# A change to a kernel

A Trainium2 kernel in Tile for eight cores. Each change is traced through the code before it is run; then its result is given, and at the end why.

## The inputs

From the reference program:

~~~python
D_MODEL = 1024
BATCH = 1
SEQ = 256
DEPTH = 2
N_ATTN = (DEPTH + 1) // 2
N_LRU = DEPTH // 2
N_DENSE = (DEPTH + 1) // 2
N_MOE = DEPTH // 2
N_HEADS = 8
HEAD_DIM = D_MODEL // N_HEADS // 2
V_DIM = 2 * HEAD_DIM
Q_BLOCK = 128
SCALE = HEAD_DIM ** -0.5
NEG_INF = -1e30
NUM_BUCKETS = 32
MAX_EXACT = NUM_BUCKETS // 2
MAX_DISTANCE = 128
D_RNN = 1280
N_LRU_BLOCKS = 10
LRU_BLOCK = D_RNN // N_LRU_BLOCKS
CONV_WIDTH = 4
LRU_C = 8.0
D_FF = 2816
N_EXPERTS = 8
TOP_K = 2
D_FF_EXPERT = 3584
NORM_EPS = 1e-6
SUBLN_EPS = 1e-5
kernel_name = "hybrid_diffattn_rglru_moe"
~~~

The reference program's inputs, by name, type and shape, before any split over the cores:

~~~text
x: bfloat16 [1, 256, 1024]
norm_mix: bfloat16 [2, 1024]
norm_ffn: bfloat16 [2, 1024]
norm_final: bfloat16 [1024]
rel_bias: bfloat16 [32, 8]
attn_w_qkv: bfloat16 [1, 1024, 3072]
attn_w_o: bfloat16 [1, 1024, 1024]
attn_lambda_q1: bfloat16 [1, 64]
attn_lambda_k1: bfloat16 [1, 64]
attn_lambda_q2: bfloat16 [1, 64]
attn_lambda_k2: bfloat16 [1, 64]
attn_subln: bfloat16 [1, 128]
lru_w_in: bfloat16 [1, 1024, 2560]
lru_conv_w: bfloat16 [1, 4, 1280]
lru_conv_b: bfloat16 [1, 1280]
lru_gate_a_w: bfloat16 [1, 10, 128, 128]
lru_gate_a_b: bfloat16 [1, 1280]
lru_gate_x_w: bfloat16 [1, 10, 128, 128]
lru_gate_x_b: bfloat16 [1, 1280]
lru_lambda: bfloat16 [1, 1280]
lru_w_out: bfloat16 [1, 1280, 1024]
ffn_w_gate: bfloat16 [1, 1024, 2816]
ffn_w_up: bfloat16 [1, 1024, 2816]
ffn_w_down: bfloat16 [1, 2816, 1024]
moe_router: bfloat16 [1, 1024, 8]
moe_w_gate: bfloat16 [1, 8, 1024, 3584]
moe_w_up: bfloat16 [1, 8, 1024, 3584]
moe_w_down: bfloat16 [1, 8, 3584, 1024]
~~~

## The kernel

This version passes the check below. Parts that the changes do not touch are left out, as marked.

~~~python
import math
import ml_dtypes
import numpy as np
import concourse.bass as bass
from concourse import mybir
f32 = mybir.dt.float32
f16 = mybir.dt.float16
bf = mybir.dt.bfloat16
i32 = mybir.dt.int32
u32 = mybir.dt.uint32
AF = mybir.ActivationFunctionType
ALU = mybir.AluOpType
AX = mybir.AxisListType
ET = mybir.EngineType
ALL = [list(range(8))]
DEPTH = 3
W8 = ("core_a", "core_b", "hbm")
PAIR = ("core_a", "core_b")
AG = "R p f -> S p R f"
def input_shard_spec():
    return {
        "rel_bias": (None, W8),
        "norm_ffn": (None, W8),
        "norm_final": (W8,),
        "attn_w_o": (None, None, W8),
        "ffn_w_gate": (None, None, W8),
        "ffn_w_up": (None, None, W8),
        "ffn_w_down": (None, W8, None),
        "lru_w_out": (None, None, W8),
        "moe_router": (None, W8, None),
        "moe_w_gate": (None, None, None, PAIR),
        "moe_w_up": (None, None, None, PAIR),
        "moe_w_down": (None, None, PAIR, None),
    }
def _bucket_onehot():
    m = np.arange(384)
    n = 255 - m
    nn = np.maximum(n, 0)
    nf = np.maximum(nn, 1).astype(np.float32)
    large = 16 + (np.log(nf / np.float32(16)) / np.float32(math.log(8.0)) * np.float32(16)).astype(np.int32)
    large = np.minimum(large, 31)
    b = np.where(n < 0, 32, np.where(nn < 16, nn, large))
    oh = np.zeros((33, 384), ml_dtypes.bfloat16)
    oh[b, m] = 1.0
    return oh
def _gather(tc, pairs):
    with tc.collective(replica_groups=ALL, shared_outs=[e for e, _ in pairs], sems=len(pairs)) as cc:
        sems = cc.sems
        incs = [cc.remote_dma_broadcast_einops(e, m, remote_sem=s, repeat=AG) for (e, m), s in zip(pairs, sems)]
        for (e, _), s, i in zip(pairs, sems, incs):
            cc.wait_inc(s, i, acquire=[e])
def _alltoall(tc, pairs):
    with tc.collective(replica_groups=ALL, shared_outs=[e for e, _ in pairs], sems=len(pairs)) as cc:
        sems = cc.sems
        incs = [cc.remote_dma_broadcast_einops(e, m, remote_sem=s, rearrange="R p S f -> S p R f") for (e, m), s in zip(pairs, sems)]
        for (e, _), s, i in zip(pairs, sems, incs):
            cc.wait_inc(s, i, acquire=[e])
def kernel(tc, ins, outs, tap=None):
    with tc.manual_schedule(engines={ET.PE, ET.Activation, ET.DVE, ET.SP, ET.Pool}):
        _body(tc, ins, outs, tap)
def _body(tc, ins, outs, tap):
    nc = tc.nc
    S, V, A, T, G = nc.sync, nc.vector, nc.scalar, nc.tensor, nc.gpsimd
    out = outs[0]
    def stt(o, i0, sc, i1, op0, op1, **k):
        return V.scalar_tensor_tensor(out=o, in0=i0, scalar=sc, in1=i1, op0=op0, op1=op1, **k)
    def dump(pool, ap, n):
        ob = pool.tile([128, n], bf, name="ob")
        V.tensor_copy(ob[:], ap)
        S.dma_start(out=out[0:128, 0:n], in_=ob[:])
    NT = [4 if l % 2 == 0 else 3 for l in range(8)]
    wgm, wum, wdm = {}, {}, {}
    DEP = mybir.DependencyInfo(mybir.DependencyClass.Sync, mybir.DependencyReason.DATA)
    issued = []
    def bulk(o, i, gate=None):
        d = S.dma_start(out=o, in_=i)
        if gate is not None:
            tc.add_manual_dep(d.ins, gate.ins.name, DEP, reason="behind an exchange")
        if len(issued) >= DEPTH:
            tc.add_manual_dep(d.ins, issued[-DEPTH].ins.name, DEP, reason="shallow queue")
        issued.append(d)
    pending = []
    def pump(n, gate=None):
        for j in range(min(n, len(pending))):
            bulk(*pending.pop(0), gate=gate if j < DEPTH else None)
    def load_expert(pool, l):
        e = par_s + l if l % 2 == 0 else l - par_s
        st = par_s * 3 if l % 2 == 0 else par_s * 4
        n = NT[l] * 128
        g = 0 if l == 7 else l
        wgm[l] = pool.tile([128, 8, n], bf, name="wgm%d" % l, tag="wgm%d" % g)
        wum[l] = pool.tile([128, 8, n], bf, name="wum%d" % l, tag="wum%d" % g)
        wdm[l] = pool.tile([128, NT[l], 1024], bf, name="wdm%d" % l, tag="wdm%d" % g)
        for w, nm in ((wgm, "moe_w_gate"), (wum, "moe_w_up")):
            src = ins[nm][0, bass.ds(e, 1), :, bass.ds(st * 128, n)].rearrange("e (k p) f -> p (e k) f", p=128)
            for q in range(2):
                pending.append((w[l][:, 4 * q:4 * q + 4, :], src[:, 4 * q:4 * q + 4, :]))
        src = ins["moe_w_down"][0, bass.ds(e, 1), bass.ds(st * 128, n), :].rearrange("e (k p) f -> p (e k) f", p=128)
        for q in range(0, NT[l], 2):
            w = min(2, NT[l] - q)
            pending.append((wdm[l][:, q:q + w, :], src[:, q:q + w, :]))
    with tc.sbuf_pool(name="keep", bufs=1) as keep, tc.psum_pool(name="jp", bufs=1) as jp:
        wz = keep.tile([128, 512], bf, name="wz")
        V.memset(wz[:], 0.0)
        jk = jp.tile([128, 512], f32, name="jk")
        def warm(n):
            for _ in range(n):
                T.matmul(jk[:], lhsT=wz[:, 0:128], rhs=wz[:], start=True, stop=True)
        NEARLY = 5
        with tc.sbuf_pool(name="pre", bufs=1) as pre:
            idf = keep.tile([128, 128], f32, name="idf")
            G.memset(idf[:], 1.0)
            G.affine_select(out=idf[:], in_=idf[:], pattern=[[-1, 128]], compare_op=ALU.is_equal, fill=0.0, base=0, channel_multiplier=1)
            rbv = pre.tile([33, 1], bf, name="rbv")
            V.memset(rbv[32:33, :], -1e30)
            onef = keep.tile([128, 128], f32, name="onef")
            V.memset(onef[:], 1.0)
            oneb = keep.tile([128, 128], bf, name="oneb")
            V.memset(oneb[:], 1.0)
            n05 = keep.tile([128, 2], f32, name="n05")
            V.memset(n05[:], -0.5)
            idb = keep.tile([128, 128], bf, name="idb")
            V.tensor_copy(idb[:], idf[:])
            idh = keep.tile([128, 128], f16, name="idh")
            V.tensor_copy(idh[:], idf[:])
            io = keep.tile([128, 512], f16, name="io")
            G.iota(io[:], pattern=[[1, 512]], base=0, channel_multiplier=0, allow_small_or_imprecise_dtypes=True)
            iof = keep.tile([128, 8], f32, name="iof")
            G.iota(iof[:], pattern=[[1, 8]], base=0, channel_multiplier=0, allow_small_or_imprecise_dtypes=True)
            tri = keep.tile([128, 128], bf, name="tri")
            G.memset(tri[:], 1.0)
            G.affine_select(out=tri[:], in_=tri[:], pattern=[[1, 128]], compare_op=ALU.is_gt, fill=0.0, base=0, channel_multiplier=-1)
            ohd = nc.inline_tensor(_bucket_onehot())
            oh = pre.tile([33, 384], bf, name="oh")
            x_sb = keep.tile([128, 2, 1024], bf, name="x_sb", tag="x3all")
            rows0 = pre.tile([8, 128], bf, name="rows0")
# ... lines 137 to 147 left out
            wqkv = pre.tile([128, 8, 3, 128], bf, name="wqkv")
# ... lines 149 to 151 left out
            rows = pre.tile([20, 128], bf, name="rows")
            lam4 = pre.tile([1, 4, 64], bf, name="lam4")
# ... lines 154 to 158 left out
            cols0 = pre.tile([128, 8], f32, name="cols0")
            cols = keep.tile([128, 20], f32, name="cols")
            x1T = pre.tile([128, 256], f32, name="x1T")
            x2T = pre.tile([128, 256], f32, name="x2T")
            oT_all = pre.tile([128, 8, 256], f16, name="oT_all", tag="xa")
            xall_f = pre.tile([128, 8, 256], f16, name="xall_f", tag="xb")
            sall_f = pre.tile([128, 8, 2], f32, name="sall_f")
            sall_l = pre.tile([128, 8, 2], f32, name="sall_l")
            dgc = pre.tile([128, 2, 4, 128], f16, name="dgc")
            xpad = pre.tile([128, 2, 260], f16, name="xpad")
            norm_at = {}
            def finish_norm(pool, sall, tag):
                s2 = pool.tile([128, 2], f32, name="s2_" + tag)
                norm_at[tag] = V.tensor_reduce(out=s2[:], in_=sall.rearrange("p r h -> p h r"), axis=AX.X, op=ALU.add)
                V.tensor_scalar(out=s2[:], in0=s2[:], scalar1=1.0 / 1024, scalar2=1e-6, op0=ALU.mult, op1=ALU.add)
                r = pool.tile([128, 2], f32, name="r_" + tag)
                G.tensor_tensor(out=r[:], in0=s2[:], in1=n05[:], op=ALU.pow)
                return r
            def spread(pool, ps, r, tag):
                d = pool.tile([128, 2, 128], f32, name="d_" + tag)
                for h in range(2):
                    V.tensor_scalar_mul(d[:, h, :], idf[:], r[:, h:h + 1])
                for h in range(2):
                    T.matmul(ps[:, h * 128:(h + 1) * 128], lhsT=onef[:], rhs=d[:, h, :], start=True, stop=True)
            tl = keep.tile([128, 2], f32, name="tl")
            def preload(func):
                A.activation(tl[:, 0:1], onef[:, 0:1], func)
            def sumsq(pool, ps, xT, tag):
                sq = pool.tile([128, 256], bf, name="sq_" + tag)
                A.activation(sq[:], xT, AF.Square)
                for h in range(2):
                    T.matmul(ps[:, h:h + 1], lhsT=sq[:, h * 128:h * 128 + 128], rhs=oneb[:, 0:1], start=True, stop=True)
                st = pool.tile([128, 2], f32, name="st_" + tag)
                norm_at["st_" + tag] = V.tensor_copy(st[:], ps[:, 0:2])
                return st
            with tc.psum_pool(name="ps0", bufs=1) as ps0, tc.sbuf_pool(name="at", bufs=1) as at:
                warm(5)
                gp = ps0.tile([1, 384], f32, name="gp", tag="m")
                T.matmul(gp[:], lhsT=rbv[:], rhs=oh[:], start=True, stop=True)
                gb = at.tile([1, 384], bf, name="gb")
                V.tensor_copy(gb[:], gp[:])
                bias = at.tile([128, 384], bf, name="bias")
# ... lines 201 to 204 left out
                par_t = keep.tile([128, 1], f32, name="par_t")
                par = par_t[:]
                wo = pre.tile([128, 8, 128], bf, name="wo")
                bulk(wo[:], ins["attn_w_o"][0].rearrange("(k p) f -> p k f", p=128))
                wgu = [keep.tile([128, 8, 384], bf, name="wgu%d" % j, tag=("wgm5", "wum5")[j]) for j in range(2)]
# ... lines 210 to 212 left out
                wd = keep.tile([128, 3, 1024], bf, name="wd", tag="wdm5")
                bulk(wd[:, 0:2, :], ins["ffn_w_down"][0, 0:256, :].rearrange("(t p) f -> p t f", p=128))
                bulk(wd[0:96, 2, :], ins["ffn_w_down"][0, 256:352, :])
                win = pre.tile([128, 8, 4, 128], bf, name="win")
# ... lines 217 to 219 left out
                gxw = pre.tile([128, 2, 2, 128], bf, name="gxw")
                bulk(gxw[:, :, 0, :], ins["lru_gate_a_w"][0, bass.ds(blk0, 2)].rearrange("b p f -> p b f"))
                bulk(gxw[:, :, 1, :], ins["lru_gate_x_w"][0, bass.ds(blk0, 2)].rearrange("b p f -> p b f"))
                wout = pre.tile([128, 10, 128], bf, name="wout")
                bulk(wout[:], ins["lru_w_out"][0].rearrange("(k p) f -> p k f", p=128))
                gf1 = keep.tile([128, 128], bf, name="gf1")
                S.dma_start(out=gf1[:], in_=ins["norm_ffn"][1:2, :].to_broadcast([128, 128]))
                gfo = keep.tile([128, 128], bf, name="gfo")
                S.dma_start(out=gfo[:], in_=ins["norm_final"][:].unsqueeze(0).to_broadcast([128, 128]))
                S.dma_start(out=par, in_=pti[bass.ds(par_s, 1), :].to_broadcast([128, 1]))
                rt = pre.tile([128, 8], bf, name="rt")
# ... lines 231 to 233 left out
                ss = at.tile([128, 2], f32, name="ss")
                junk = at.tile([128, 2, 1024], bf, name="junk")
                pc = ps0.tile([128, 8], bf, name="pc", tag="m")
# ... lines 237 to 240 left out
                xT_ps = [ps0.tile([128, 4, 256], bf, name="xT_ps%d" % i) for i in range(2)]
                xgT = at.tile([128, 8, 256], f16, name="xgT")
# ... lines 243 to 246 left out
                t0 = at.tile([128, 2], f32, name="t0")
                V.tensor_scalar(out=t0[:], in0=ss[:], scalar1=1.0 / 1024, scalar2=1e-6, op0=ALU.mult, op1=ALU.add)
                r0 = at.tile([128, 2], f32, name="r0")
# ... lines 250 to 259 left out
                q_ps = [ps0.tile([128, 256], f32, name="q_ps%d" % t) for t in range(2)]
                qT = at.tile([128, 2, 256], f16, name="qT")
                for k in range(8):
                    T.matmul(q_ps[0][:], lhsT=wqkv[:, k, 0, :], rhs=xgT[:, k, :], start=k == 0, stop=k == 7)
                rB = ps0.tile([128, 256], f32, name="rB", tag="xT_ps0")
                spread(at, rB, r0, "a")
                lp = at.tile([1, 2, 64], f32, name="lp")
                V.tensor_tensor(out=lp[:], in0=lam4[:, 0::2, :], in1=lam4[:, 1::2, :], op=ALU.mult)
                ls = at.tile([1, 2], f32, name="ls")
                V.tensor_reduce(out=ls[:], in_=lp[:], axis=AX.X, op=ALU.add)
                le = at.tile([1, 2], f32, name="le")
                A.activation(le[:], ls[:], AF.Exp)
                rBs = at.tile([128, 256], f32, name="rBs")
# ... lines 273 to 277 left out
                v_ps = ps0.tile([128, 2, 128], f32, name="v_ps", tag="xT_ps1")
                v = at.tile([128, 2, 128], f16, name="v")
                for k in range(8):
                    T.matmul(v_ps[:, 0, :], lhsT=xgT[:, k, 0:128], rhs=wqkv[:, k, 2, :], start=k == 0, stop=k == 7)
                RNG = [(0, 128), (128, 384)]
                sc = ps0.tile([128, 2, 512], f32, name="sc")
# ... lines 284 to 290 left out
                nl = at.tile([1, 1], f32, name="nl")
                stt(nl[:], le[:, 1:2], -0.2, le[:, 0:1], ALU.add, ALU.subtract)
                nl_ps = ps0.tile([128, 1], f32, name="nl_ps", tag="m")
                T.matmul(nl_ps[:], lhsT=onef[0:1, :], rhs=nl[:], start=True, stop=True)
                nlb = at.tile([128, 1], f32, name="nlb")
                for k in range(8):
                    T.matmul(v_ps[:, 1, :], lhsT=xgT[:, k, 128:256], rhs=wqkv[:, k, 2, :], start=k == 0, stop=k == 7)
                mx = [at.tile([128, 2], f32, name="mx%d" % i) for i in range(2)]
                sm = [at.tile([128, 2], f32, name="sm%d" % i) for i in range(2)]
                p_sb = [at.tile([128, 2, hi - lo], f16, name="p_sb%d" % lo) for lo, hi in RNG]
                oT = at.tile([128, 256], f16, name="oT")
# ... lines 302 to 309 left out
                pc1 = ps0.tile([128, 20], bf, name="pc1", tag="m")
# ... lines 311 to 313 left out
                BL = [[0], [0, 1]]
                a_sb = [at.tile([128, 128 * (1 + q)], f16, name="a_sb%d" % q) for q in range(2)]
                aT = [at.tile([128, 1 + q, 128], f16, name="aT%d" % q) for q in range(2)]
                on = [at.tile([128, 128], f16, name="on%d" % q) for q in range(2)]
                oj = [at.tile([128, 128], f32, name="oj%d" % q) for q in range(2)]
                tmp = [{nm: at.tile([128, 1], f32, name="t_%s%d" % (nm, q)) for nm in ("rs", "cf", "e0", "so", "to", "ro")} for q in range(2)]
                warm(2)
                def mix(q):
                    s0, t_ = sm[q][:, 0:1], tmp[q]
                    V.reciprocal(t_["rs"][:], sm[q][:, 1:2])
                    stt(t_["cf"][:], s0, nlb[:], t_["rs"][:], ALU.mult, ALU.mult)
                    stt(a_sb[q][:], p_sb[q][:, 1, :], t_["cf"][:], p_sb[q][:, 0, :], ALU.mult, ALU.add)
                    stt(t_["e0"][:], s0, 1e-5 / 0.64, s0, ALU.mult, ALU.mult)
                    for b_ in BL[q]:
                        T.transpose(aT_ps[q][:, b_, :], a_sb[q][:, b_ * 128:b_ * 128 + 128], idh[:])
                def weigh(q):
                    V.tensor_copy(aT[q][:], aT_ps[q][:])
                    for b_ in BL[q]:
                        T.matmul(o_ps[q][:], lhsT=aT[q][:, b_, :], rhs=v[:, b_, :], start=b_ == 0, stop=b_ == q)
                    A.activation(oj[q][:], o_ps[q][:], AF.Square, accum_out=tmp[q]["so"][:])
                def root(q):
                    stt(tmp[q]["to"][:], tmp[q]["so"][:], 1.0 / 128 / 0.64, tmp[q]["e0"][:], ALU.mult, ALU.add)
                    G.tensor_tensor(out=tmp[q]["ro"][:], in0=tmp[q]["to"][:], in1=n05[:, 0:1], op=ALU.pow)
                def scaled(q):
                    V.tensor_scalar_mul(on[q][:], o_ps[q][:], tmp[q]["ro"][:])
                    T.transpose(oT_ps[q][:], on[q][:], idh[:])
                def put(q):
                    return V.tensor_scalar_mul(oT[:, q * 128:q * 128 + 128], oT_ps[q][:], cols[:, 3:4])
                V.tensor_copy(cols[:], pc1[:])
                aT_ps = [ps0.tile([128, 1 + q, 128], f16, name="aT_ps%d" % q, tag=("q_ps0", "m")[q]) for q in range(2)]
                o_ps = [ps0.tile([128, 128], f32, name="o_ps%d" % q, tag=("q_ps1", "xT_ps1")[q]) for q in range(2)]
                mix(0)
                weigh(0)
                oT_ps = [ps0.tile([128, 128], f16, name="oT_ps%d" % q, tag=("xT_ps0", "q_ps0")[q]) for q in range(2)]
                mix(1)
                root(0)
                weigh(1)
                warm(3)
                scaled(0)
                root(1)
                put(0)
                warm(2)
                scaled(1)
                oT_at = put(1)
                _gather(tc, [(oT_all[:], oT[:])])
                pump(1, oT_at)
                xo_ps = ps0.tile([128, 256], bf, name="xo_ps", tag="m")
                for h in range(2):
                    T.transpose(xo_ps[:, h * 128:(h + 1) * 128], x_sb[:, h, bass.ds(own, 128)], idb[:])
                warm(10)
                xoT = at.tile([128, 256], f32, name="xoT")
                V.tensor_copy(xoT[:], xo_ps[:])
                xoTg = at.tile([128, 256], f32, name="xoTg")
                V.tensor_scalar_mul(xoTg[:], xoT[:], cols[:, 1:2])
                spl = pre.tile([128, 2], f32, name="spl")
                t2 = pre.tile([128, 2], f32, name="t2")
# ... lines 370 to 377 left out
                hb = pre.tile([128, 4], f32, name="hb")
                V.tensor_scalar_mul(hb[:], cols[:, 4:8], 0.5)
                rtg = pre.tile([128, 16], f32, name="rtg")
                x1_ps = ps0.tile([128, 256], f32, name="x1_ps", tag="xT_ps0")
                for k in range(8):
                    T.matmul(x1_ps[:], lhsT=wo[:, k, :], rhs=oT_all[:, k, :], start=k == 0, stop=k == 7)
                xg1 = pre.tile([128, 256], f16, name="xg1")
# ... lines 385 to 388 left out
                sp_ps = ps0.tile([128, 2], f32, name="sp_ps", tag="m")
                st1 = sumsq(pre, sp_ps, x1T[:], "f")
                pump(8, norm_at["st_f"])
                preload(AF.Silu)
                _gather(tc, [(xall_f[:], xg1[:]), (sall_f[:], st1[:])])
                warm(10)
                V.tensor_tensor(out=spl[:], in0=spl[:], in1=t2[:], op=ALU.add)
                sp4 = pre.tile([128, 2], f32, name="sp4")
                nsp4 = pre.tile([128, 2], f32, name="nsp4")
                V.tensor_scalar_mul(sp4[:], spl[:], 4.0)
                V.tensor_scalar_mul(nsp4[:], spl[:], -4.0)
                x1Tg = pre.tile([128, 256], f32, name="x1Tg")
                V.tensor_scalar_mul(x1Tg[:], x1T[:], cols[:, 0:1])
            with tc.psum_pool(name="ps1", bufs=1, reuse_waits="tile") as ps1, tc.sbuf_pool(name="ff", bufs=1, reuse_waits="tile") as ff:
                rf = ps1.tile([128, 256], f32, name="rf")
                rfs = ff.tile([128, 256], f32, name="rfs")
                dn = [ps1.tile([128, 2, 256], f32, name="dn%d" % i) for i in range(4)]
                aT_f = ff.tile([128, 3, 256], f16, name="aT_f")
                dT = ff.tile([128, 8, 256], f16, name="dT")
                HW = [128, 128, 96]
                gu_f = {}
                def up_f(t):
                    w = HW[t]
                    if t == 2:
                        gu_f[t] = [ps1.tile([128, 256], f32, name="gu_f2%d" % j, tag=("rf", "gu_f0")[j])[:] for j in range(2)]
                    else:
                        gu = ps1.tile([128, 2, 256], f32, name="gu_f%d" % t, tag="gu_f%d" % t)
                        gu_f[t] = [gu[:, j, :] for j in range(2)]
                    for j in range(2):
                        for k in range(8):
                            T.matmul(gu_f[t][j][0:w], lhsT=wgu[j][:, k, t * 128:t * 128 + w], rhs=xall_f[:, k, :], start=k == 0, stop=k == 7)
                def act_f(t):
                    w = HW[t]
                    tg, tu, sg = [ff.tile([128, 256], f32, name="%s%d" % (nm, t)) for nm in ("tg", "tu", "sgf")]
                    V.tensor_tensor(out=tg[0:w], in0=gu_f[t][0][0:w], in1=rfs[0:w], op=ALU.mult)
                    A.activation(sg[0:w], tg[0:w], AF.Silu)
                    V.tensor_tensor(out=tu[0:w], in0=gu_f[t][1][0:w], in1=rfs[0:w], op=ALU.mult)
                    V.tensor_tensor(out=aT_f[0:w, t, :], in0=tu[0:w], in1=sg[0:w], op=ALU.mult)
                def down_f(t):
                    w = HW[t]
                    for k in range(8):
                        T.matmul(dn[k // 2][:, k % 2, :], lhsT=wd[0:w, t, k * 128:k * 128 + 128], rhs=aT_f[0:w, t, :], start=t == 0 and k % 2 == 0, stop=t == 2 and k % 2 == 1)
                r1 = finish_norm(ff, sall_f[:], "f")
                up_f(0)
# ... lines 433 to 442 left out
                for i in range(4):
                    dT_at = (A.copy if i % 2 else V.tensor_copy)(dT[:, 2 * i:2 * i + 2, :], dn[i][:])
                dall = pre.tile([128, 8, 256], f16, name="dall", tag="xc")
                _alltoall(tc, [(dall[:], dT[:])])
                pump(2, dT_at)
                warm(13)
                V.tensor_scalar_mul(rtg[:, 0:8], rt[:], cols[:, 2:3])
                for j in range(2):
                    V.tensor_copy(rtg[:, 8 + j:16:2], rtg[:, 1 - j:8:2])
                x2_ps = ps1.tile([128, 256], f32, name="x2_ps", tag="gu_f0")
                for k in range(8):
                    T.matmul(x2_ps[:], lhsT=idh[:], rhs=dall[:, k, :], start=k == 0, stop=k == 7)
                xg2 = pre.tile([128, 256], f16, name="xg2")
                stt(xg2[:], x2_ps[:], cols[:, 0:1], x1Tg[:], ALU.mult, ALU.add)
                V.tensor_tensor(out=x2T[:], in0=x2_ps[:], in1=x1T[:], op=ALU.add)
                if tap == "x2T":
                    return dump(ff, x2T[:], 256)
                sp2_ps = ps1.tile([128, 2], f32, name="sp2_ps", tag="gu_f1")
                st2 = sumsq(pre, sp2_ps, x2T[:], "l")
                pump(10, norm_at["st_l"])
                preload(AF.Exp)
                xall_l = pre.tile([128, 8, 256], f16, name="xall_l", tag="xa")
                _gather(tc, [(xall_l[:], xg2[:]), (sall_l[:], st2[:])])
                x2o_ps = ps1.tile([128, 2, 128], f32, name="x2o_ps", tag="rf")
                for h in range(2):
                    T.transpose(x2o_ps[:, h, :], x2T[:, h * 128:h * 128 + 128], idf[:])
                x2o = keep.tile([128, 2, 128], f32, name="x2o")
                V.tensor_copy(x2o[:], x2o_ps[:])
                warm(9)
            with tc.psum_pool(name="ps2", bufs=1, reuse_waits="tile") as ps2, tc.sbuf_pool(name="lr", bufs=1, reuse_waits="tile") as lr:
                def t22(nm, dt=f32):
                    return lr.tile([128, 2, 256], dt, name=nm)
                y, xc = t22("y", f16), t22("xc", f16)
                ta, ti, av, a2, tz, hs, gg, g2 = [t22(n) for n in ("ta", "ti", "av", "a2", "tz", "hs", "gg", "g2")]
                yall = [pre.tile([128, 8, 256], f16, name="yall%d" % b, tag=("xb", "xc")[b]) for b in range(2)]
                rb = ps2.tile([128, 256], f32, name="rb")
                rbs = lr.tile([128, 256], f32, name="rbs")
                xb_ps = [ps2.tile([128, 256], f32, name="xb_ps%d" % i) for i in range(2)]
                gt_ps = [ps2.tile([128, 256], f32, name="gt_ps%d" % i) for i in range(2)]
                cv_ps = [ps2.tile([128, 256], f32, name="cv_ps%d" % i) for i in range(2)]
                r2 = finish_norm(lr, sall_l[:], "l")
                load_expert(keep, 5)
                def proj(ps, j, ks):
                    for k in ks:
                        T.matmul(ps[:], lhsT=win[:, k, j, :], rhs=xall_l[:, k, :], start=k == 0, stop=k == 7)
                def pad(b_):
                    V.tensor_tensor(out=xpad[:, b_, 3:259], in0=xb_ps[b_][:], in1=rbs[:], op=ALU.mult)
                def conv(b_):
                    for j in range(4):
                        T.matmul(cv_ps[b_][:], lhsT=dgc[:, b_, j, :], rhs=xpad[:, b_, j:j + 256], start=j == 0, stop=j == 3)
                    A.activation(xc[:, b_, :], cv_ps[b_][:], AF.Identity, bias=cols[:, 10 + b_:11 + b_])
                gx_ps = [[None, None], [None, None]]
                def gates(b_):
                    for j in range(2):
                        gx_ps[b_][j] = ps2.tile([128, 256], f32, name="gx%d%d" % (b_, j), tag="%s_ps%d" % (("xb", "cv")[j], b_))
                        T.matmul(gx_ps[b_][j][:], lhsT=gxw[:, b_, j, :], rhs=xc[:, b_, :], start=True, stop=True)
# ... lines 499 to 506 left out
                def rec(b_):
                    A.activation(ta[:, b_, :], gx_ps[b_][0][:], AF.Tanh, scale=0.5, bias=hb[:, b_:b_ + 1])
                    A.activation(av[:, b_, :], ta[:, b_, :], AF.Exp, scale=nsp4[:, b_:b_ + 1], bias=nsp4[:, b_:b_ + 1])
# ... lines 510 to 522 left out
                def a_part(b_):
                    V.tensor_tensor(out=a2[:, b_, :], in0=av[:, b_, :], in1=av[:, b_, :], op=ALU.mult)
                    stt(tz[:, b_, :], a2[:, b_, :], 1.0, tz[:, b_, :], ALU.add, ALU.mult)
                def g_part(b_):
                    V.tensor_tensor(out=gg[:, b_, :], in0=gt_ps[b_][:], in1=rbs[:], op=ALU.mult)
                    V.tensor_tensor(out=g2[:, b_, :], in0=gg[:, b_, :], in1=gg[:, b_, :], op=ALU.mult)
                    stt(g2[:, b_, :], g2[:, b_, :], 1.0 / 0.044715, gg[:, b_, :], ALU.add, ALU.mult)
                    A.activation(g2[:, b_, :], g2[:, b_, :], AF.Tanh, scale=0.044715 * math.sqrt(2.0 / math.pi))
# ... lines 531 to 544 left out
                    y_at = stt(y[:, b_, :], hs[:, b_, :], 0.5, gg[:, b_, :], ALU.mult, ALU.mult)
                if tap == "y":
                    return dump(lr, y[:].rearrange("p a f -> p (a f)"), 512)
                _gather(tc, [(yall[b_][:], y[:, b_, :]) for b_ in range(2)])
                pump(3, y_at)
                warm(26)
                x3T_ps = ps2.tile([128, 256], f32, name="x3T_ps", tag="xb_ps0")
                x3_ps = ps2.tile([128, 2, 128], f32, name="x3_ps", tag="cv_ps0")
                for b_ in range(2):
                    for R in range(5):
                        T.matmul(x3T_ps[:], lhsT=wout[:, 2 * R + b_, :], rhs=yall[b_][:, R, :], start=b_ + R == 0, stop=b_ == 1 and R == 4)
                    for h in range(2):
                        for R in range(5):
                            T.matmul(x3_ps[:, h, :], lhsT=yall[b_][:, R, h * 128:h * 128 + 128], rhs=wout[:, 2 * R + b_, :],
                                     start=b_ + h + R == 0, stop=b_ + h == 2 and R == 4)
                x3T = lr.tile([128, 256], f32, name="x3T")
                V.tensor_tensor(out=x3T[:], in0=x3T_ps[:], in1=x2T[:], op=ALU.add)
                sq3 = lr.tile([128, 256], bf, name="sq3")
                A.activation(sq3[:], x3T[:], AF.Square)
                preload(AF.Silu)
                lg_ps = ps2.tile([128, 2, 17], f32, name="lg_ps", tag="xb_ps1")
# ... lines 566 to 569 left out
                st3 = lr.tile([128, 34], f32, name="st3")
                V.tensor_copy(st3[:], lg_ps[:].rearrange("p a f -> p (a f)"))
                x3o = keep.tile([128, 2, 128], f32, name="x3o")
                V.tensor_tensor(out=x3o[:], in0=x3_ps[:], in1=x2o[:], op=ALU.add)
                if tap == "x3":
                    return dump(lr, x3o[:].rearrange("p a f -> p (a f)"), 256)
                x3g = keep.tile([128, 256], f16, name="x3g")
                x3g_at = V.tensor_tensor(out=x3g[:].rearrange("p (a f) -> p a f", a=2), in0=x3o[:], in1=gf1[:].unsqueeze(1).to_broadcast([128, 2, 128]), op=ALU.mult)
                x3all = keep.tile([128, 8, 256], f16, name="x3all", tag="x3all")
                st3all = keep.tile([128, 8, 34], f32, name="st3all")
                _gather(tc, [(st3all[:], st3[:]), (x3all[:], x3g[:])])
                warm(8)
        with tc.sbuf_pool(name="mo", bufs=1, reuse_waits="tile") as mo, tc.psum_pool(name="ps3", bufs=1, reuse_waits="tile") as ps3:
            sgs = [mo.tile([128, 256], bf, name="sg%d" % i) for i in range(2)]
            ybs = [mo.tile([128, 8, 256], f16, name="yb%d" % i) for i in range(2)]
            gus = [ps3.tile([128, 2, 256], f32, name="gu%d" % i) for i in range(3)]
            for z in sgs + gus:
                V.memset(z[:], 0.0)
            load_expert(mo, 6)
            load_expert(keep, 7)
            pump(99, x3g_at)
            sv = st3all[:].rearrange("p r (a f) -> p a f r", a=2)
            lg = mo.tile([128, 2, 8], f32, name="lg")
            V.tensor_reduce(out=lg[:], in_=sv[:, :, bass.ds(par_s * 8, 8), :], axis=AX.X, op=ALU.add)
            rr = mo.tile([128, 2], f32, name="rr")
# ... lines 595 to 599 left out
            m8 = mo.tile([128, 2, 8], f32, name="m8")
            i8 = mo.tile([128, 2, 8], u32, name="i8")
            oh2 = mo.tile([128, 2, 2, 8], f32, name="oh2")
            M = mo.tile([128, 2, 8], bf, name="M")
# ... lines 604 to 607 left out
            i8f = mo.tile([128, 2, 2], f32, name="i8f")
# ... lines 609 to 612 left out
            pos_ps = ps3.tile([128, 3, 8], f32, name="pos_ps", tag="dp0")
# ... lines 614 to 617 left out
            T.matmul(pos_ps[:, 2, :], lhsT=oneb[:], rhs=M[:, 1, :], start=False, stop=True)
            warm(4)
            rM = mo.tile([128, 2, 8], f32, name="rM")
            V.tensor_tensor(out=rM[:], in0=M[:], in1=rr[:].unsqueeze(2).to_broadcast([128, 2, 8]), op=ALU.mult)
            pos = mo.tile([128, 3, 8], f32, name="pos")
            V.tensor_copy(pos[:], pos_ps[:])
            cnt = pos[:, 2, :]
            regi = mo.tile([1, 16], i32, name="regi")
            V.tensor_scalar_max(regi[:, 0:8], cnt[0:1], 1.0)
            P = [mo.tile([128, 2, 256], bf, name="P%d" % l, tag="P%d" % (l % 2)) for l in range(8)]
            def build_p(l):
                for h in range(2):
                    V.tensor_scalar(out=P[l][:, h, :], in0=io[:, 0:256], scalar1=pos[:, h, l:l + 1], scalar2=rM[:, h, l:l + 1], op0=ALU.is_equal, op1=ALU.mult)
                    yield
            for _ in build_p(0):
                pass
            pairc = mo.tile([128, 4], f32, name="pairc")
            base = mo.tile([128, 4], f32, name="base")
# ... lines 636 to 639 left out
            off = mo.tile([128, 2, 8], f32, name="off")
# ... lines 641 to 644 left out
            V.tensor_copy(regi[:, 8:16], off[0:1, 0, :])
            for _ in build_p(1):
                pass
            Y = mo.tile([128, 8, 768], f16, name="Y")
            xg = [mo.tile([128, 8, 256], bf, name="xgm%d" % l, tag="xgm%d" % (l % 2)) for l in range(8)]
            ac = [mo.tile([128, 4, 256], bf, name="ac%d" % l, tag="ac%d" % (l % 2)) for l in range(8)]
            sT = [T.shape_register(i) for i in range(4)]
            sA = [A.shape_register(i) for i in range(6)]
            def load(eng, i, lo, hi):
                return nc.s_assert_within(eng.value_load(regi[0:1, i:i + 1]), lo, hi, skip_runtime_bounds_check_because="counts of 256 tokens, at least 1, and their sums below 512")
            def set_t(l):
                n = load(T, l, 1, 256)
                T.move_shape([sT[l % 4]], [[(1, n)]])
            def set_a(l):
                n = load(A, l, 1, 256)
                A.move_shape([sA[l % 3]], [[(1, n)]])
                A.move_shape([sA[3 + l % 3]], [[(1, n), (256, 2)]])
            def gather(l, kp):
                s = sT[l % 4]
                gp = ps3.tile([128, 2, 256], f32, name="gp%d_%d" % (l, kp), tag=("ga0", "ga1", "dp0", "dp1")[kp if l == 0 else kp % 2])
                for j in range(2):
                    k = 2 * kp + j
                    for h in range(2):
                        T.matmul(gp[:, j, :].shape_from_register(s), lhsT=x3all[:, k, h * 128:h * 128 + 128],
                                 rhs=P[l][:, h, :].shape_from_register(s), start=h == 0, stop=h == 1)
                sa = sA[3 + l % 3]
                A.activation(xg[l][:, 2 * kp:2 * kp + 2, :].shape_from_register(sa), gp[:].shape_from_register(sa), AF.Copy)
            ctr = [0]
            def up(l, t):
                s = sT[l % 4]
                gu = gus[ctr[0] % 3]
                sg_ = sgs[ctr[0] % 2]
                ctr[0] += 1
                for j, w in enumerate((wgm[l], wum[l])):
                    for k in range(8):
                        T.matmul(gu[:, j, :].shape_from_register(s), lhsT=w[:, k, t * 128:t * 128 + 128],
                                 rhs=xg[l][:, k, :].shape_from_register(s), start=k == 0, stop=k == 7)
                A.activation(sg_[:].shape_from_register(sA[l % 3]), gu[:, 0, :].shape_from_register(sA[l % 3]), AF.Silu)
                V.tensor_tensor(out=ac[l][:, t, :], in0=sg_[:], in1=gu[:, 1, :], op=ALU.mult)
            def down(l, kps):
                s = sT[l % 4]
                yb = ybs[l % 2]
                for kp in kps:
                    dp = ps3.tile([128, 2, 256], f32, name="dp%d_%d" % (l, kp), tag="dp%d" % (kp % 2))
                    for j in range(2):
                        k = 2 * kp + j
                        for t in range(NT[l]):
                            T.matmul(dp[:, j, :].shape_from_register(s), lhsT=wdm[l][:, t, k * 128:k * 128 + 128],
                                     rhs=ac[l][:, t, :].shape_from_register(s), start=t == 0, stop=t == NT[l] - 1)
                    sa = sA[3 + l % 3]
                    A.activation(yb[:, 2 * kp:2 * kp + 2, :].shape_from_register(sa), dp[:].shape_from_register(sa), AF.Copy)
                if 3 not in kps:
                    return
                if l < 6:
                    G.tensor_copy(Y[:, :, bass.ds(load(G, 8 + l, 0, 512), 256)], yb[:])
                else:
                    V.tensor_copy(Y[:, :, bass.ds(vo6[0], 256)], yb[:])
            vo6, vo7 = [], []
            def down_last():
                l, s = 7, sT[7 % 4]
                for kp in range(4):
                    dp = gus[(ctr[0] + kp) % 3]
                    for j in range(2):
                        k = 2 * kp + j
                        for t in range(NT[l]):
                            T.matmul(dp[:, j, :].shape_from_register(s), lhsT=wdm[l][:, t, k * 128:k * 128 + 128],
                                     rhs=ac[l][:, t, :].shape_from_register(s), start=t == 0, stop=t == NT[l] - 1)
                    if kp % 2:
                        A.activation(Y[:, 2 * kp:2 * kp + 2, bass.ds(vo7[1], 256)], dp[:], AF.Copy)
                    else:
                        V.tensor_copy(Y[:, 2 * kp:2 * kp + 2, bass.ds(vo7[0], 256)], dp[:])
            gt = mo.tile([128, 2, 2], f32, name="gt")
            sl = mo.tile([128, 2, 2, 2], f32, name="sl")
            def slots():
                dv = mo.tile([128, 2], f32, name="dv")
                V.tensor_tensor(out=dv[:], in0=m8[:, :, 0], in1=m8[:, :, 1], op=ALU.subtract)
                yield
                V.tensor_tensor(out=dv[:], in0=dv[:], in1=rr[:], op=ALU.mult)
                yield
                A.activation(dv[:], dv[:], AF.Tanh, scale=0.5)
                yield
                V.tensor_scalar(out=gt[:, :, 0], in0=dv[:], scalar1=0.5, scalar2=0.5, op0=ALU.mult, op1=ALU.add)
                yield
                V.tensor_scalar(out=gt[:, :, 1], in0=dv[:], scalar1=-0.5, scalar2=0.5, op0=ALU.mult, op1=ALU.add)
                yield
                slo = mo.tile([128, 2, 2, 2], f32, name="slo")
                for o in range(2):
                    slot = mo.tile([128, 2, 8], f32, name="slot%d" % o)
                    ohs = mo.tile([128, 2, 2, 8], f32, name="ohs%d" % o)
                    V.tensor_tensor(out=slot[:], in0=pos[:, 0:2, :], in1=off[:, o, :].unsqueeze(1).to_broadcast([128, 2, 8]), op=ALU.add)
                    yield
                    V.tensor_tensor(out=ohs[:], in0=oh2[:], in1=slot[:].unsqueeze(2).to_broadcast([128, 2, 2, 8]), op=ALU.mult)
                    yield
                    V.tensor_reduce(out=slo[:, o], in_=ohs[:], axis=AX.X, op=ALU.add)
                    yield
                sd = mo.tile([128, 2, 2], f32, name="sd")
                V.tensor_tensor(out=sd[:], in0=slo[:, 1], in1=slo[:, 0], op=ALU.subtract)
                yield
                stt(sl[:, 0], sd[:], par, slo[:, 0], ALU.mult, ALU.add)
                yield
                stt(sd[:], sd[:], par, slo[:, 1], ALU.mult, ALU.subtract)
                yield
                V.tensor_scalar_mul(sl[:, 1], sd[:], -1.0)
                yield
            Gma = keep.tile([128, 2, 4, 256], f16, name="Gma")
            pgas = [keep.tile([128, 2, 512], f16, name="pga%d" % o, tag=("wum1", "wdm1")[o]) for o in range(2)]
            def combine_matrix(o):
                pga = pgas[o]
                for h in range(2):
                    pg2 = mo.tile([128, 512], f16, name="pg2%d%d" % (o, h), tag="pg2")
                    V.tensor_scalar(out=pga[:, h, :], in0=io[:], scalar1=sl[:, o, h, 0:1], scalar2=gt[:, h, 0:1], op0=ALU.is_equal, op1=ALU.mult)
                    yield
                    V.tensor_scalar(out=pg2[:], in0=io[:], scalar1=sl[:, o, h, 1:2], scalar2=gt[:, h, 1:2], op0=ALU.is_equal, op1=ALU.mult)
                    yield
                    V.tensor_tensor(out=pga[:, h, :], in0=pga[:, h, :], in1=pg2[:], op=ALU.add)
                    yield
            def combine_transposed(o):
                pga = pgas[o]
                Gp = ps3.tile([128, 4, 256], f16, name="Gp%d" % o, tag="dp%d" % o)
                for q in range(4):
                    for h in range(2):
                        T.transpose(Gp[:, q, h * 128:h * 128 + 128], pga[:, h, q * 128:q * 128 + 128], idh[:])
                for q in range(4):
                    (A.copy if q % 2 else V.tensor_copy)(Gma[:, o, q], Gp[:, q])
            def all_background():
                for l in range(2, 6):
                    yield from build_p(l)
                for i, _ in enumerate(slots()):
                    if i < 3 or i % 3 == 2:
                        yield
                yield from build_p(6)
                yield from build_p(7)
                for o in range(2):
                    yield from combine_matrix(o)
            background = all_background()
            def step(n):
                for _ in range(n):
                    next(background, None)
            set_t(0)
            set_a(0)
            for kp in range(4):
                gather(0, kp)
            set_t(1)
            set_t(2)
            set_a(1)
            for l in range(8):
                more = l < 7
                up(l, 0)
                step(more)
                if more:
                    gather(l + 1, 0)
                if l == 7:
                    vo6.append(load(V, 14, 0, 512))
                    vo7.append(load(V, 15, 0, 512))
                    vo7.append(load(A, 15, 0, 512))
                if l:
                    down(l - 1, [0] if more else [0, 1])
                up(l, 1)
                step(more)
                if l:
                    down(l - 1, [1, 2] if more else [2, 3])
                if more:
                    gather(l + 1, 1)
                if NT[l] == 4:
                    up(l, 2)
                    step(1)
                if more:
                    gather(l + 1, 2)
                    if l:
                        down(l - 1, [3])
                    gather(l + 1, 3)
                if l < 5:
                    set_t(l + 3)
                up(l, NT[l] - 1)
                step(more)
                if l < 6:
                    set_a(l + 2)
            down_last()
            yr = [keep.tile([128, 8, 256], f16, name="yr%d" % i, tag=("wgm2", "wum2")[i]) for i in range(2)]
            _alltoall(tc, [(yr[i][:], Y[:, :, i * 256:i * 256 + 256]) for i in range(2)])
            step(99)
            combine_transposed(0)
            combine_transposed(1)
            warm(4)
            Yt = keep.tile([128, 2, 4, 128], f16, name="Yt", tag="wgm3")
            x4o = mo.tile([128, 2, 128], f32, name="x4o")
            pay = mo.tile([128, 2, 128], bf, name="pay")
            payf = mo.tile([128, 2], f32, name="payf")
            sj = mo.tile([128, 2, 128], f32, name="sj")
            xp = [ps3.tile([128, 128], f32, name="xp%d" % h, tag="gu%d" % h) for h in range(2)]
            def turn(i, o):
                yp = ps3.tile([128, 2, 128], f32, name="yp%d%d" % (i, o), tag=("ga0", "ga1", "dp0", "dp1")[2 * i + o])
                for q in range(2):
                    for k in range(4):
                        T.matmul(yp[:, q, :], lhsT=yr[i][:, 2 * k + o, q * 128:q * 128 + 128], rhs=idh[:], start=k == 0, stop=k == 3)
                (A.copy if o else V.tensor_copy)(Yt[:, o, 2 * i:2 * i + 2, :], yp[:])
            def merge(i, os):
                for h in range(2):
                    for o in os:
                        for q in (2 * i, 2 * i + 1):
                            T.matmul(xp[h][:], lhsT=Gma[:, o, q, h * 128:h * 128 + 128], rhs=Yt[:, o, q, :], start=o + q == 0, stop=o == 1 and q == 3)
            turn(0, 0)
            turn(0, 1)
# ... lines 848 to 859 left out
            pfall = mo.tile([128, 8, 2], f32, name="pfall")
            pall = keep.tile([128, 8, 256], bf, name="pall", tag="wdm2")
            _gather(tc, [(pfall[:], payf[:]), (pall[:], pay[:].rearrange("p a f -> p (a f)"))])
            pv = pall[:].rearrange("p r (a f) -> p a r f", a=2)
            fs = mo.tile([128, 2], f32, name="fs")
            V.tensor_reduce(out=fs[:], in_=pfall[:].rearrange("p r a -> p a r"), axis=AX.X, op=ALU.add)
            V.tensor_scalar(out=fs[:], in0=fs[:], scalar1=1.0 / 1024, scalar2=1e-6, op0=ALU.mult, op1=ALU.add)
            fr = mo.tile([128, 2], f32, name="fr")
            G.tensor_tensor(out=fr[:], in0=fs[:], in1=n05[:], op=ALU.pow)
            ob = keep.tile([128, 2, 1024], bf, name="ob", tag="wgm1")
# ... lines 870 to 873 left out
~~~

## The check

Each version is built for the chip and then run in the instruction-level simulator with its race detector on. The run must end, and the outputs must be finite and agree with the reference within bounds. A version can fail by a data race, a semaphore race, a deadlock, NaN or inf, wrong values, a read of memory that it has not written, or a refusal by the build. The simulator fills memory that was never written with NaN and refuses most reads of bytes that still belong to an earlier tile. Tile gives a tile its slot at its first write; tiles of one tag take their slots in the order in which the code first writes them, while other ready work may be reordered; a deadlock over slots is found when the kernel is built.

## Change 1, to the kernel above

~~~diff
--- before.py
+++ after.py
@@ -49,6 +49,22 @@
         incs = [cc.remote_dma_broadcast_einops(e, m, remote_sem=s, repeat=AG) for (e, m), s in zip(pairs, sems)]
         for (e, _), s, i in zip(pairs, sems, incs):
             cc.wait_inc(s, i, acquire=[e])
+class _Exchanges:
+    def __init__(self, tc, outs):
+        self.cm = tc.collective(replica_groups=ALL, shared_outs=outs, sems=len(outs))
+        self.cc = self.cm.__enter__()
+        self.sems = list(self.cc.sems)
+    def send(self, pairs, **pattern):
+        now = [(e, m, self.sems.pop(0)) for e, m in pairs]
+        incs = [self.cc.remote_dma_broadcast_einops(e, m, remote_sem=s, **pattern) for e, m, s in now]
+        for (e, _, s), i in zip(now, incs):
+            self.cc.wait_inc(s, i, acquire=[e])
+    def gather(self, pairs):
+        self.send(pairs, repeat=AG)
+    def alltoall(self, pairs):
+        self.send(pairs, rearrange="R p S f -> S p R f")
+    def close(self):
+        self.cm.__exit__(None, None, None)
 def _alltoall(tc, pairs):
     with tc.collective(replica_groups=ALL, shared_outs=[e for e, _ in pairs], sems=len(pairs)) as cc:
         sems = cc.sems
@@ -443,7 +459,9 @@
                 for i in range(4):
                     dT_at = (A.copy if i % 2 else V.tensor_copy)(dT[:, 2 * i:2 * i + 2, :], dn[i][:])
                 dall = pre.tile([128, 8, 256], f16, name="dall", tag="xc")
-                _alltoall(tc, [(dall[:], dT[:])])
+                xall_l = pre.tile([128, 8, 256], f16, name="xall_l", tag="xa")
+                ex = _Exchanges(tc, [dall[:], xall_l[:], sall_l[:]])
+                ex.alltoall([(dall[:], dT[:])])
                 pump(2, dT_at)
                 warm(13)
                 V.tensor_scalar_mul(rtg[:, 0:8], rt[:], cols[:, 2:3])
@@ -461,8 +479,8 @@
                 st2 = sumsq(pre, sp2_ps, x2T[:], "l")
                 pump(10, norm_at["st_l"])
                 preload(AF.Exp)
-                xall_l = pre.tile([128, 8, 256], f16, name="xall_l", tag="xa")
-                _gather(tc, [(xall_l[:], xg2[:]), (sall_l[:], st2[:])])
+                ex.gather([(xall_l[:], xg2[:]), (sall_l[:], st2[:])])
+                ex.close()
                 x2o_ps = ps1.tile([128, 2, 128], f32, name="x2o_ps", tag="rf")
                 for h in range(2):
                     T.transpose(x2o_ps[:, h, :], x2T[:, h * 128:h * 128 + 128], idf[:])
@@ -545,7 +563,10 @@
                     y_at = stt(y[:, b_, :], hs[:, b_, :], 0.5, gg[:, b_, :], ALU.mult, ALU.mult)
                 if tap == "y":
                     return dump(lr, y[:].rearrange("p a f -> p (a f)"), 512)
-                _gather(tc, [(yall[b_][:], y[:, b_, :]) for b_ in range(2)])
+                x3all = keep.tile([128, 8, 256], f16, name="x3all", tag="x3all")
+                st3all = keep.tile([128, 8, 34], f32, name="st3all")
+                ex = _Exchanges(tc, [yall[0][:], yall[1][:], st3all[:], x3all[:]])
+                ex.gather([(yall[b_][:], y[:, b_, :]) for b_ in range(2)])
                 pump(3, y_at)
                 warm(26)
                 x3T_ps = ps2.tile([128, 256], f32, name="x3T_ps", tag="xb_ps0")
@@ -575,15 +596,16 @@
                     return dump(lr, x3o[:].rearrange("p a f -> p (a f)"), 256)
                 x3g = keep.tile([128, 256], f16, name="x3g")
                 x3g_at = V.tensor_tensor(out=x3g[:].rearrange("p (a f) -> p a f", a=2), in0=x3o[:], in1=gf1[:].unsqueeze(1).to_broadcast([128, 2, 128]), op=ALU.mult)
-                x3all = keep.tile([128, 8, 256], f16, name="x3all", tag="x3all")
-                st3all = keep.tile([128, 8, 34], f32, name="st3all")
-                _gather(tc, [(st3all[:], st3[:]), (x3all[:], x3g[:])])
+                ex.gather([(st3all[:], st3[:]), (x3all[:], x3g[:])])
+                ex.close()
                 warm(8)
         with tc.sbuf_pool(name="mo", bufs=1, reuse_waits="tile") as mo, tc.psum_pool(name="ps3", bufs=1, reuse_waits="tile") as ps3:
             sgs = [mo.tile([128, 256], bf, name="sg%d" % i) for i in range(2)]
             ybs = [mo.tile([128, 8, 256], f16, name="yb%d" % i) for i in range(2)]
             gus = [ps3.tile([128, 2, 256], f32, name="gu%d" % i) for i in range(3)]
-            for z in sgs + gus:
+            for z in gus:
+                A.copy(z[:], wz[:].rearrange("p (a f) -> p a f", a=2))
+            for z in sgs:
                 V.memset(z[:], 0.0)
             load_expert(mo, 6)
             load_expert(keep, 7)
@@ -702,13 +724,18 @@
             vo6, vo7 = [], []
             def down_last():
                 l, s = 7, sT[7 % 4]
-                for kp in range(4):
-                    dp = gus[(ctr[0] + kp) % 3]
+                dps = [gus[(ctr[0] + kp) % 3] for kp in range(4)]
+                def part(kp, ts):
                     for j in range(2):
                         k = 2 * kp + j
-                        for t in range(NT[l]):
-                            T.matmul(dp[:, j, :].shape_from_register(s), lhsT=wdm[l][:, t, k * 128:k * 128 + 128],
-                                     rhs=ac[l][:, t, :].shape_from_register(s), start=t == 0, stop=t == NT[l] - 1)
+                        for t in ts:
+                            T.matmul(dps[kp][:, j, :].shape_from_register(s), lhsT=wdm[l][:, t, k * 128:k * 128 + 128],
+                                     rhs=ac[l][:, t, :].shape_from_register(s), start=j + t == 0, stop=j == 1 and t == NT[l] - 1)
+                for kp in range(2):
+                    part(kp, range(NT[l] - 1))
+                for kp in range(4):
+                    part(kp, range(NT[l] - 1 if kp < 2 else 0, NT[l]))
+                    dp = dps[kp]
                     if kp % 2:
                         A.activation(Y[:, 2 * kp:2 * kp + 2, bass.ds(vo7[1], 256)], dp[:], AF.Copy)
                     else:
@@ -767,15 +794,19 @@
                 for q in range(4):
                     (A.copy if q % 2 else V.tensor_copy)(Gma[:, o, q], Gp[:, q])
             def all_background():
-                for l in range(2, 6):
+                def some_slots():
+                    for i, _ in enumerate(slots()):
+                        if i < 3 or i % 3 == 2:
+                            yield
+                def matrices():
+                    for o in range(2):
+                        yield from combine_matrix(o)
+                sl_, mt_ = some_slots(), matrices()
+                for l, others, n in ((2, sl_, 2), (3, sl_, 2), (4, sl_, 3), (5, mt_, 0), (6, mt_, 3), (7, mt_, 9)):
                     yield from build_p(l)
-                for i, _ in enumerate(slots()):
-                    if i < 3 or i % 3 == 2:
+                    for _ in range(n):
+                        next(others, None)
                         yield
-                yield from build_p(6)
-                yield from build_p(7)
-                for o in range(2):
-                    yield from combine_matrix(o)
             background = all_background()
             def step(n):
                 for _ in range(n):
@@ -790,7 +821,7 @@
             for l in range(8):
                 more = l < 7
                 up(l, 0)
-                step(more)
+                step(1)
                 if more:
                     gather(l + 1, 0)
                 if l == 7:
@@ -800,14 +831,14 @@
                 if l:
                     down(l - 1, [0] if more else [0, 1])
                 up(l, 1)
-                step(more)
+                step(1)
                 if l:
                     down(l - 1, [1, 2] if more else [2, 3])
                 if more:
                     gather(l + 1, 1)
                 if NT[l] == 4:
                     up(l, 2)
-                    step(1)
+                    step(2)
                 if more:
                     gather(l + 1, 2)
                     if l:
@@ -823,9 +854,11 @@
             yr = [keep.tile([128, 8, 256], f16, name="yr%d" % i, tag=("wgm2", "wum2")[i]) for i in range(2)]
             _alltoall(tc, [(yr[i][:], Y[:, :, i * 256:i * 256 + 256]) for i in range(2)])
             step(99)
+            warm(3)
             combine_transposed(0)
+            warm(6)
             combine_transposed(1)
-            warm(4)
+            warm(7)
             Yt = keep.tile([128, 2, 4, 128], f16, name="Yt", tag="wgm3")
             x4o = mo.tile([128, 2, 128], f32, name="x4o")
             pay = mo.tile([128, 2, 128], bf, name="pay")
~~~

### Trace

1. The hunks in order.
 - `_Exchanges`: holds one `tc.collective` open over several sends, one semaphore per out.
 - FFN end: `xall_l` (tag "xa") is created earlier; `dall`, `xall_l` and `sall_l` share one collective, closed after the second send.
 - LRU end: `x3all` (tag "x3all") and `st3all` are created earlier; four outs share one collective.
 - `gus` are zeroed by `A.copy` from `wz`; `sgs` keep `V.memset`.
 - `down_last` is split by `part`, with new start/stop flags on the `gus` banks.
 - `all_background` is reordered and the `step` counts change; tags P0, P1, wum1, wdm1, pg2.
 - `warm` counts around `combine_transposed` change; bank of `jk`.

2. Semaphores of `_Exchanges`. Can two sends meet one wait? `sems=len(outs)` gives 3 for the first object. `alltoall` pops one and `gather` pops two, leaving 0. The second object has 4 and pops 2, then 2. Each `wait_inc(s, i, acquire=[e])` uses its own popped semaphore and the increment returned for that send. No semaphore serves twice. The patterns `repeat=AG` and `"R p S f -> S p R f"` are the old ones, with the old shapes.

3. Early opening. Opening tells peers that all outs may be written, so each out's old bytes must be finished with by then.
 - `xall_l` takes tag "xa" from `oT_all`, whose reader is the `x1_ps` loop, issued before the FFN.
 - `sall_l` has its own slot.
 - `dall` takes "xc", as before.
 - `x3all` takes the slot of `x_sb`, whose last printed read is the `xo_ps` transposes in the attention part.
 - `st3all` is new.
 - `yall[0]` follows `xall_f` in "xb" and `yall[1]` follows `dall` in "xc"; `dall` is last read by the `x2_ps` loop, and its collective is closed before the second opens.
 
 Every old reader precedes the opening in program order, so the slot grant waits on something that can finish.

4. Reads inside the open collective. `dall` is read by `T.matmul(x2_ps[:], ... rhs=dall[:, k, :])` before `close()`. The line between is `wait_inc(..., acquire=[e])` for `dall`, executed in `send`. Likewise `yall` is acquired before the `x3T_ps` loop. `xall_l`, `sall_l`, `x3all` and `st3all` are acquired in the second sends, and all their readers come later.

5. Could a core wait for a peer that waits for it? The second send needs `xg2` and `st2`, which depend on `dall` only, acquired from the first send. The second object's later send needs `st3` and `x3g`, which depend on `yall`. No first send depends on a second. Sources `dT`, `y` and `st3` lie in pools left after `close()`. The tap returns leave a collective open, but only when a tap is asked for.

6. Zeroing of `gus`. Is the operand legal? `wz` is bf16 [128,512], rearranged to [128,2,256], zeroed by `V.memset` at the start. The output is fp32 in PSUM, which the Trainium skill's PSUM page allows to ScalarE as a 4-byte write. Three `gu` banks, ga0, ga1, dp0, dp1 and `jk` make eight. All three `gus` are written before `up` touches them, so columns past n hold 0 when `V.tensor_tensor` reads `gu[:, 1, :]` whole. `sgs` remain cleared by `V.memset`.

7. `down_last`. NT sums to 28, so `ctr[0]` is 28 and `dps` are gus[1], gus[2], gus[0], gus[1]. NT[7] is 3.
 - `part(0, range(2))`: j=0,t=0 has start; j=0,t=1 adds; j=1,t=0 has no start; j=1,t=1 adds.
 - `part(0, range(2,3))`: t=2 adds to both halves, with stop at j=1.
 
 Does j=1,t=0 add to stale data? [128,2,256] fp32 is exactly 2 KiB, one bank. The PSUM page says a start clears the written-bits of the whole bank on the quadrants written (all 128 partitions here), so j=1's first matmul overwrites. The start of j=0 precedes j=1 on PE, where matmuls run in program order. The open group in gus[2] is another bank, so neither start clears the other's bits.

8. Reuse of gus[1] by kp=3. Order: partials of kp 0 and 1; finish kp 0, V copy; finish kp 1, ACT copy; kp 2 whole, V copy; kp 3 whole with start. kp 3's first write follows the V read of kp 0 in the trace, and Tile orders that write after the read. gus[0], last used by `up(7,2)` (ctr 27), is met only by kp 2. `ac[7][:, 2, :]` is read only in the last part, after `up(7,2)` wrote it. Columns past n are finite leftovers, copied whole as before and not selected by the slots.

9. Background count. Steps per l: even 1+1+2+1=5; odd 1+1+1=3; l=7 has 1+1=2. Total 5+3+5+3+5+3+5+2=31. Supply: 2+2, 2+2, 2+3, 2+0, 2+3, 2+9 = 31. `slots` yields 15 times; those kept are i = 0, 1, 2, 5, 8, 11, 14, seven, against n = 2+2+3. The seventh stops after `sl[:, 1]` is written. `matrices` yields 12, taken 3+9. Nothing is dropped, and `sl` and `gt` are complete before the first matrix line.

10. P slots by step. P[l] shares a slot with P[l-2], and `gather(l)` is in trip l-1.
 - Trip 0: steps 1, 2 write P2 (P0's readers were before the loop); steps 3, 4 slots; step 5, after `gather(1,3)`, writes P3's first half into P1's slot.
 - Trip 1: step 6 finishes P3; `gather(2,0)` follows P2; steps 7, 8 slots.
 - Trip 2: steps 9, 10 write P4 after all of gather(2); steps 11-13 finish the slots.
 - Trip 3: steps 14, 15 write P5 after gather(3); step 16, the trip's last, starts P6 after `gather(4,3)`.
 - Trip 4: step 17 ends P6, steps 18-20 matrices, step 21 starts P7 after `gather(5,3)`.
 - Trip 5: step 22 ends P7, after which `gather(6,0)` reads P6.
 - Trip 6: gather(7) reads P7.
 - Trip 7: steps 30, 31 end the matrices.
 
 No P write precedes its predecessor's readers in the code, and none comes after its own reader.

11. `pgas[0]` (tag wum1) is first written at step 18 in trip 4; `up(1,2)` was in trip 1. `pgas[1]` (wdm1) starts at step 26; `down(1,[3])` was in trip 2. DVE thus waits only on PE work already ahead of it. `pg2` is written and consumed in turn on DVE, with waits from Tile. `slots` reads `m8`, `rr`, `pos`, `off`, `oh2`, all made before the loop as far as printed.

12. The extra `warm` matmuls write only `jk` from `wz`. PE reaches `combine_transposed` after them; `Gp` takes dp0 and dp1 as before.

13. Weighing. No fault was found. The riskiest new access is a peer's early write into `x3all` and `xall_l`; it is closed by the shared_outs given at opening and by the old readers being issued earlier. The bank flags of `down_last` close on the whole-bank clear. What remains is how the builder treats a collective held open over other work, on which the Trainium skill does not say. The forecast is a pass.

Verdict before the run: it passes the check (chance of passing: 84 in 100).

### Result

The version passed the check.

## Why change 1 passed

A near version deadlocked:

~~~text
concourse.bass_interp.DeadlockException: Deadlock detected!
Tile P5_1029 (needed by I-1305, InstTensorScalarPtr from kernel.py::652) is waiting for a slot of tag 'P1' of pool 'mo' (bufs=1); all of that tag's slots are held by P3_1027.
If the tiles on a line above must be live at the same time, raise bufs= for their tag or give some of them another tag.
Core 0, ins I-1379, InstTensorTensor from kernel.py::705 deadlocked waiting for instruction I-1305, InstTensorScalarPtr from kernel.py::652 to start in instruction I-1379
Core 0, ins I-1380, InstTensorScalarPtr from kernel.py::652 deadlocked waiting for instruction I-1379, InstTensorTensor from kernel.py::705 to start in instruction I-1380
[cut]
~~~

From that version to this one:

~~~diff
--- before.py
+++ after.py
@@ -795,13 +795,17 @@
                     (A.copy if q % 2 else V.tensor_copy)(Gma[:, o, q], Gp[:, q])
             def all_background():
-                for l in range(2, 6):
+                def some_slots():
+                    for i, _ in enumerate(slots()):
+                        if i < 3 or i % 3 == 2:
+                            yield
+                def matrices():
+                    for o in range(2):
+                        yield from combine_matrix(o)
+                sl_, mt_ = some_slots(), matrices()
+                for l, others, n in ((2, sl_, 2), (3, sl_, 2), (4, sl_, 3), (5, mt_, 0), (6, mt_, 3), (7, mt_, 9)):
                     yield from build_p(l)
-                for i, _ in enumerate(slots()):
-                    if i < 3 or i % 3 == 2:
+                    for _ in range(n):
+                        next(others, None)
                         yield
-                yield from build_p(6)
-                yield from build_p(7)
-                for o in range(2):
-                    yield from combine_matrix(o)
             background = all_background()
             def step(n):
~~~

The fragile place is where `build_p` runs relative to the reads of the tile that holds its slot. P[l] takes the slot of P[l-2], whose last reader is `gather(l - 2, 3)` in trip l-3. The deciding rule is in the code and the message: one slot per P tag, and under `tc.manual_schedule` with DVE listed a DVE write that waits for a slot holds the DVE work after it.

The new `step` counts give 5 steps in trip 0 and 3 in trip 1. In the near version all of `for l in range(2, 6)` came first, so steps 1 to 4 built P2 and P3, steps 5 and 6 P4, and step 7 began P5. That is after `up(1, 1)`, while P3 is read only in trip 2. The message shows this: P5 waits for 'P1', held by P3_1027, and I-1379, the `V.tensor_tensor` into `ac`, waits for I-1305. It is likely `up(1, 2)`'s. `down(1, [0])` needs that `ac` before PE reaches `gather(3, 1)`, so P3 is never released.

The tuple `(2, sl_, 2), (3, sl_, 2), (4, sl_, 3)` puts seven slot steps between the builds. P5 then starts at step 14, in trip 3, after `gather(3, 3)`.

The original kernel kept the old order but took 4 steps in trip 0, so step 7 fell after `up(1, 2)`'s `V.tensor_tensor`.

On a chip. No chip run of this version is shown, and a pass in the simulator leaves that open.

The trace in hindsight. Step 10 decided it: its placement of P3 to P7 recounts correctly, as do step 9's 31 steps and step 7's banks gus[1], gus[2], gus[0], gus[1].

Step 4 is false where it says the `wait_inc` line is "executed in `send`" as what stands between: by default it executes nothing, and the later reads of `dall` do the waiting. Its conclusion still holds.

Step 6's claim that columns past n hold 0 is true only at first: once an expert with more tokens has used a `gu` bank, the columns past a later, smaller n hold finite leftovers. This does no harm, since the matmuls of `down` read only n columns of `ac`.

Step 13 calls the peers' early write "the riskiest new access"; the near run shows the order of `build_p` was the place that breaks. Step 3 rested on left-out lines for the last read of `x_sb`. The pass settles, for the simulator, the open doubt about a collective held open over other work.

To carry over. When a change alters how many background steps run per trip, recount in which trip each one-slot tile is first written, and check that the last reader of the slot's earlier tile does not depend on work queued behind that write on the same engine.
